# A change to a kernel

A Trainium2 kernel in raw Bass. Each change is traced through the code before it is run; then its result is given, and at the end why.

## The inputs

From the reference program:

~~~python
D_MODEL = 2048
BATCH = 1
SEQ = 512
DEPTH = 2
DEC_BATCH = 8
DEC_SEQ = 16
PAST_LEN = 128
CHUNK = 64
PLE_DIM = 256
POOL_W = 1024
POOL_WINDOWS = (2, 4, 8, 16)
POOL_GROUPS = len(POOL_WINDOWS)
POOL_GW = POOL_W // POOL_GROUPS
POOL_HIST = max(POOL_WINDOWS) - 1
RET_HEADS = 4
RET_DK = 256
RET_DV = 256
RET_W = RET_HEADS * RET_DV
MIX_W = POOL_W + RET_W
IN_W = 2 * POOL_W + 2 * RET_HEADS * RET_DK + 2 * RET_W
ROPE_BASE = 10000.0
EPS = 1e-6
GN_EPS = 1e-5
kernel_name = 'hymba_pool_retnet_streaming_step'
_drawn_inputs = setup_inputs
def setup_inputs(seed: int = 0) -> dict:
    key = jax.random.key(seed)
    ks = jax.random.split(key, 20)
    f32 = jnp.float32
    nrm = lambda k, s, sc: jax.random.normal(k, s, f32) * sc
    return {
        'x_prompt': nrm(ks[0], (BATCH, SEQ, D_MODEL), 1.0),
        'x_sample': nrm(ks[1], (DEC_BATCH, DEC_SEQ, D_MODEL), 1.0),
        'p_prompt': nrm(ks[2], (DEPTH, BATCH, SEQ, PLE_DIM), 1.0),
        'p_sample': nrm(ks[3], (DEPTH, DEC_BATCH, DEC_SEQ, PLE_DIM), 1.0),
        'state_pool': nrm(ks[4], (DEPTH, DEC_BATCH, POOL_HIST, POOL_W), 1.0),
        'state_ret': nrm(ks[5], (DEPTH, DEC_BATCH, RET_HEADS, RET_DK, RET_DV), 0.1),
        'g_mix': 1.0 + nrm(ks[6], (DEPTH, D_MODEL), 0.02),
        'w_in': nrm(ks[7], (DEPTH, D_MODEL, IN_W), D_MODEL ** -0.5),
        'w_pool': nrm(ks[8], (DEPTH, POOL_GROUPS, POOL_GW, POOL_GW), POOL_GW ** -0.5),
        'pool_scale': 1.0 + nrm(ks[9], (DEPTH, POOL_W), 0.02),
        'g_gn': 1.0 + nrm(ks[10], (DEPTH, RET_W), 0.02),
        'w_out': nrm(ks[11], (DEPTH, MIX_W, D_MODEL), MIX_W ** -0.5),
        'g_ple': 1.0 + nrm(ks[12], (DEPTH, D_MODEL), 0.02),
        'w_pg': nrm(ks[13], (DEPTH, D_MODEL, D_MODEL), D_MODEL ** -0.5),
        'w_ple': nrm(ks[14], (DEPTH, PLE_DIM, D_MODEL), PLE_DIM ** -0.5),
        'g_final': 1.0 + nrm(ks[15], (D_MODEL,), 0.02),
    }
def setup_inputs(seed=0):
    import zlib
    import numpy as np
    out = dict(_drawn_inputs(seed))
    spreads = {}
    factors = {'pool_scale': 6.807, 'g_gn': 6.091, 'g_ple': 8.0, 'g_final': 2.746}
    for name, (base, spread) in spreads.items():
        noise = np.random.default_rng([zlib.crc32(name.encode()), seed]).standard_normal(out[name].shape)
        drawn = base * np.exp(spread * noise) if base else spread * noise
        out[name] = __import__('jax').numpy.asarray(drawn.astype(out[name].dtype))
    for name, factor in factors.items():
        out[name] = (out[name] * factor).astype(out[name].dtype)
    return out
~~~

## The kernel

This version passes the check below. Parts that the changes do not touch are left out, as marked.

~~~python
from contextlib import ExitStack
import concourse.bass as bass
from concourse import mybir
F32 = mybir.dt.float32
F32R = mybir.dt.float32r
ALU = mybir.AluOpType
ACT = mybir.ActivationFunctionType
P = 128
D = 2048
DEPTH = 2
NPT = 4
NP = NPT * P
NT = NPT + 1
TOK = NT * P
SB, SL = 8, 16
HEADS = 4
DH = 256
# ... lines 18 to 21 left out
NW = 512
KT = D // P
PAIRS = KT // 2
EPS, GN_EPS = 1e-6, 1e-5
RET0 = HEADS * DH
G_OUT = D // NW
KINDS = ("uq", "kv", "gt") * HEADS + ("out",) * G_OUT + ("pg",) * G_OUT
G_LAYER = len(KINDS)
SEGMENTS = {"uq": slice(0, 3, 2), "kv": slice(3, 5), "gt": slice(1, 6, 4)}
Q_OUT, Q_PG = HEADS * 3, HEADS * 3 + G_OUT
K_PLAIN = tuple(range(KT))
K_OUT = (0, 1, 2, 3, 4, 5, 8, 9, 10, 11, 12, 13, 6, 7, 14, 15)
K_PG = (0, 1, 2, 3, 4, 5, 8, 9, 10, 11, 6, 7, 12, 13, 14, 15)
ORDERS = (K_PG, K_OUT, K_PG)
def order_of(q):
    n = q % G_LAYER
    return K_PG if n == 0 or n >= Q_PG else K_OUT if n >= Q_OUT else K_PLAIN
# ... lines 39 to 45 left out
    return out
# ... lines 47 to 68 stand in the diff
EMPTIED = emptied()
UNIT = side_units()
def ready(*key):
    return UNIT[key] + 1
def freed(*key):
    return UNIT[key] + 3
def count(q, t):
    return EMPTIED[q, t][1]
# ... lines 77 to 81 left out
C_VP = C_D2 + NT
# ... lines 83 to 85 left out
PC = (0, KT, 2 * KT)
PC_LAYER = 3 * KT
PC_FIN = DEPTH * PC_LAYER
STREAMS = (0, 4, 2, 6, 1, 5, 3, 7)
BLOCK = 2 * SL
STACK = 3 * SL
STACK_BASE = 64
STACK_ROWS = STACK_BASE + STACK
X_GROUPS = ((0, 1), (1, 2), (2, 3), (3, 4), (4, 8), (8, 12), (12, 16))
# ... lines 95 to 100 stand in the diff
        def sb(name, shape, dt=F32):
# ... lines 102 to 108 left out
        def sem(name):
            return ctx.enter_context(nc.semaphore(name))
        HT = sb("HT", [P, KT, NP])
        HS = sb("HS", [P, D])
        Ahi = sb("Ahi", [P, KT, TOK], F32R)
        Alo = sb("Alo", [P, KT, TOK], F32R)
# ... lines 115 to 117 left out
        Z = sb("Z", [P, NT, NW])
        qT, pT_hi = shared(("qT", [P, 2, TOK], F32), ("pT_hi", [P, 2, TOK], F32R))
        kT, pT_lo = shared(("kT", [P, 2, TOK], F32), ("pT_lo", [P, 2, TOK], F32R))
        ST = sb("ST", [P, NT, P])
        Sp = sb("Sp", [P, 2, DH])
        vd = sb("vd", [P, 2, DH])
        XF, X = shared(("XF", [P, 4, NW], F32), ("X", [P, 4, NW], F32R))
# ... lines 125 to 131 left out
        ident = sb("ident", [P, P])
        ones = sb("ones", [P, P])
        par = sb("par", [P, PC_FIN + KT])
# ... lines 135 to 151 left out
        pT = XF[:].rearrange("p a n -> p (a n)")[:, 0:2 * TOK].rearrange("p (c n) -> p c n", c=2)
# ... lines 153 to 161 left out
        def o_tokens(h):
            return HT[:, HEADS * 2 + 2 * h:HEADS * 2 + 2 * h + 2].rearrange("p a n -> p (a n)") \
                .rearrange("p (t c) -> p t c", t=NPT)
# ... lines 165 to 170 stand in the diff
                k = K_PG[2 * p - 4]
                return Ahi[:, k:k + 2, 0:NP], Alo[:, k:k + 2, 0:NP]
            return Whi[:, p % 2], Wlo[:, p % 2]
        def pairs_in(q, s):
            if q == DEPTH * G_LAYER - 1 and s >= 10:
                return {10: (PAIRS - 2,), 11: (PAIRS - 1,)}.get(s, ())
            return (s // 2 + 1,) if s % 2 == 0 else ()
        kv_parts = nc.dram_tensor("kv_parts", [P, 3, NW], F32, kind="Internal").ap()
# ... lines 179 to 184 stand in the diff
        w_landed = [sem("w_landed0"), sem("w_landed1")]
        w_hi, w_lo, w_used = sem("w_hi"), sem("w_lo"), sem("w_used")
        xs_first = sem("xs_first")
        w_first, first_w, first_hi, first_lo = (sem(n) for n in ("w_first", "first_w", "first_hi", "first_lo"))
# ... lines 189 to 195 stand in the diff
        head_in, upool_out, x_zeroed = sem("head_in"), sem("upool_out"), sem("x_zeroed")
        zeros_out, x_cleared = sem("zeros_out"), sem("x_cleared")
        s_in = [sem(f"s_in{j}") for j in range(4)]
        s_out = [sem(f"s_out{j}") for j in range(4)]
        sp_out = sem("sp_out")
# ... lines 201 to 205 left out
        o_norm, silu_done, mix_done, hs_mix = sem("o_norm"), sem("silu_done"), sem("mix_done"), sem("hs_mix")
        hres_out, res_in = sem("hres_out"), sem("res_in")
        p_in, p_high, p_low = sem("p_in"), sem("p_high"), sem("p_low")
        wple_in, wple_high, wple_low = sem("wple_in"), sem("wple_high"), sem("wple_low")
        sig_done, gated, h_new = sem("sig_done"), sem("gated"), sem("h_new")
# ... lines 211 to 228 left out
        def settle(e):
            e.sem_inc(settled, 1)
# ... lines 231 to 277 left out
        def _(po):
# ... lines 279 to 289 left out
            po.dma_start(ident[:], a["c_ident"]).then_inc(ident_in, 16)
            po.wait_ge(a_lo, 13)
            po.dma_start(rope[:], a["c_rope"]).then_inc(rope_in, 16)
            po.wait_ge(zeroed, 3)
            def rsqrt(n):
# ... lines 295 to 311 stand in the diff
                    po.dma_start(zeros, X[0:STACK_BASE, :, 0:DH].bitcast(F32)).then_inc(zeros_out, 16)
                rsqrt(2 * l + 1)
                settle(po)
                for h in range(HEADS):
                    hh = l * HEADS + h
                    q = l * G_LAYER + 3 * h
                    if hh:
# ... lines 319 to 324 stand in the diff
                    def load_state(b, n):
                        if 2 * hh + n:
# ... lines 327 to 329 left out
                            settle(po)
                        po.dma_start(Ss[:, b % 4], st_v[l, STREAMS[b], h]).then_inc(s_in[b % 4], 16)
                    def store_state(b):
# ... lines 333 to 340 stand in the diff
                    po.wait_ge(acc_out["A"], count(q, NPT))
                    settle(po)
# ... lines 343 to 347 left out
                    po.wait_ge(side_free, freed("map", l, h, 1))
                    settle(po)
                    for rows, cols in ((slice(0, STACK_BASE), slice(DH, NW)), (slice(STACK, STACK_BASE), slice(0, DH)),
# ... lines 351 to 360 stand in the diff
                    po.wait_ge(gn_in, hh + 1)
                    settle(po)
# ... lines 363 to 389 stand in the diff
            po.wait_ge(ssq_done, 2 * DEPTH * G_OUT + 3)
            settle(po)
            nc.gpsimd.tensor_tensor(HS[:, 0:D // 2], HS[:, 0:D // 2], gfin_lo, ALU.mult).then_inc(gmul_done, 1)
# ... lines 393 to 411 left out
        def _(ac):
# ... lines 413 to 427 left out
            def conv_hi(c, i):
                l, part = divmod(c, 3)
                k = ORDERS[part][i]
                scale = par[:, l * PC_LAYER + PC[part] + k:][:, 0:1]
# ... lines 432 to 434 left out
                else:
                    last_q = l * G_LAYER + (0, Q_OUT, Q_PG)[part] - 1
                    ac.wait_ge(w_used, last_q * PAIRS + order_of(last_q).index(k) // 2 + 3)
                    if part == 0:
                        ac.wait_ge(h_new, H_NEW * (l - 1) + (k // 4 * 2 + 1 if k < 12 else 6 + k - 11))
# ... lines 440 to 456 stand in the diff
                    for p in pairs_in(q, s):
                        hi(q * PAIRS + p)
                    jobs(s)
# ... lines 460 to 490 left out
            nc.scalar.activation(Whi[:, 0, 1], raw[:, 0, 1], ACT.Copy).then_inc(w_hi, 1)
            conv_hi(0, 1)
            for l in range(DEPTH):
# ... lines 494 to 500 stand in the diff
                        ac.wait_ge(a_lo, KT)
                    for t in (2, 3):
                        empty(q, t, Z[:, t])
                    empty(q, NPT, Z[:, NPT], scale=rstd[:, NPT:NT])
                def kv_and_gates(h, extra=lambda s: None):
# ... lines 506 to 583 left out
                def first_jobs(s):
# ... lines 585 to 608 left out
                                square_sample(0, g)
# ... lines 610 to 617 stand in the diff
                        if s == 15:
                            load_table(2 * l + 1, ACT.Silu)
                stream(l * G_LAYER, first_jobs)
# ... lines 621 to 626 left out
                def last_gate_jobs(s):
                    if 2 <= s < 8:
# ... lines 629 to 639 stand in the diff
                    if s == 12:
                        ac.wait_ge(p_in, 16 * (l + 1))
                        ac.wait_ge(os_ready, HEADS * (l + 1))
                        nc.scalar.activation(pT_hi[:], pT, ACT.Copy).then_inc(p_high, 1)
                def later_out_jobs(s, g):
                    if s == 3:
                        ac.wait_ge(acc_out["V"], count(l * G_LAYER + Q_OUT + g - 1, NPT))
                        ac.wait_ge(hs_mix, HEADS * (l + 1))
                    squares(2 * l + 1, g - 1, s, 3)
                    if g == G_OUT - 1:
                        if 2 <= s < 12:
# ... lines 651 to 658 stand in the diff
                def split_wple(g):
                    ac.wait_ge(wple_in, (l * G_OUT + g + 1) * 16)
                    if g:
                        ac.wait_ge(side_ready, ready("ple", l, g - 1, NT - 1))
                    else:
                        ac.wait_ge(p_low, l + 1)
                    nc.scalar.activation(wple_hi, wple, ACT.Copy).then_inc(wple_high, 1)
# ... lines 666 to 672 stand in the diff
                    squares(2 * l + 1, G_OUT - 1, s, 3)
# ... lines 674 to 677 left out
                def later_pg_jobs(s, g):
# ... lines 679 to 684 left out
                    if g == G_OUT - 1 and l + 1 == DEPTH:
                        for k in {9: (0,), 10: (1,), 11: (2,)}.get(s, ()):
                            ac.wait_ge(sq_done, 2 * DEPTH * KT + 12)
                            nc.scalar.activation(HT[:, k], HT[:, k], ACT.Copy,
                                                 scale=par[:, PC_FIN + k:PC_FIN + k + 1]).then_inc(g_done, 1)
# ... lines 690 to 697 stand in the diff
                        if q == DEPTH * G_LAYER - 1 and t == NPT - 1:
                            left, right = slice(0, NP // 2), slice(NP // 2, NP)
# ... lines 700 to 734 left out
        def _(ve):
# ... lines 736 to 754 left out
            def residue(out, whole, k, col, lead):
                return nc.vector.scalar_tensor_tensor(out=out, in0=whole, scalar=par[:, col + k:col + k + 1],
                                                      in1=lead.bitcast(F32), op0=ALU.mult, op1=ALU.subtract)
            def conv_lo(c, i):
                l, part = divmod(c, 3)
                k, col = ORDERS[part][i], l * PC_LAYER + PC[part]
                ve.wait_ge(a_hi, c * KT + i + 1)
                if c == 0:
# ... lines 763 to 774 stand in the diff
                        lo(q * PAIRS + p)
                    jobs(s)
            def evac(key, write):
                ve.wait_ge(side_ready, ready(*key))
# ... lines 779 to 824 left out
                nc.vector.tensor_tensor(out, acc[:, t], rstd_row[:], ALU.mult).then_inc(acc_out["V"], 1)
# ... lines 826 to 838 left out
            for l in range(DEPTH):
                def first_jobs(s):
# ... lines 841 to 849 left out
                            add_square(0, 2 * s - 7)
# ... lines 851 to 858 stand in the diff
                        mean_square(2 * l)
                    if s == 13:
                        diagonals(2 * l)
                    if s == 14:
                        rstd_rows(2 * l)
                        ve.wait_ge(cs_in, 16 * (l + 1))
                        nc.vector.tensor_tensor(cs[:], cs[:], rstd_row[:].unsqueeze(1).to_broadcast([P, 2, NP]),
                                                ALU.mult).then_inc(cs_scaled, 1)
                def heads_uq(h):
# ... lines 868 to 881 stand in the diff
                    ve.wait_ge(rope_in, 16)
                def kv_and_gates(h, extra=lambda s: None):
                    hh, q = l * HEADS + h, l * G_LAYER + 3 * h + 1
                    out_cols = slice(RET0 + h * DH, RET0 + (h + 1) * DH)
                    oT = o_tokens(h)
                    u = Z[:, 0:2]
                    sums = [u] + [wide[j % 2] for j in range(h + 1)]
                    def double(j):
                        d, src, dst = 2 ** j, sums[j], sums[j + 1]
# ... lines 891 to 981 left out
                    def finish_norm():
# ... lines 983 to 985 left out
                        for t in (NPT, *range(NPT)):
                            o = oT[:, t] if t < NPT else HS[:, out_cols]
                            last = nc.vector.tensor_scalar(o, o, mv[:, t, 0:1], gr[:, t:t + 1],
# ... lines 989 to 994 stand in the diff
                            evac(("k", l, h, 0), copy(kT[:, 0, 0:NP]))
                            evac(("k", l, h, 1), copy(kT[:, 1, 0:NP]))
# ... lines 997 to 1005 left out
                            evac(("sc", l, h, 0), lambda bank: nc.vector.tensor_tensor(
                                ST[:, 0:NPT], bank.rearrange("p (c n) -> p c n", c=NPT),
                                head[:, C_MASKP:C_MASKP + P].unsqueeze(1).to_broadcast([P, NPT, P]), ALU.mult))
                        if s == 6:
                            evac(("sc", l, h, 1), lambda bank: nc.vector.tensor_tensor(
                                ST[:, NPT], bank[:, 0:P], head[:, C_MASKS:C_MASKS + P], ALU.mult))
# ... lines 1012 to 1052 left out
                def last_gate_jobs(s):
                    if 2 <= s < 8:
# ... lines 1055 to 1062 stand in the diff
                    ve.wait_ge(res_in, (l * G_OUT + g + 1) * 32)
                    for t in range(NT):
                        if t < NPT:
                            ve.wait_ge(acc_ready, q * NPT + t + 1)
                        else:
                            ve.wait_ge(w_used, q * PAIRS + PAIRS + 2)
# ... lines 1069 to 1094 stand in the diff
                    stream(l * G_LAYER + Q_OUT + g, lambda s: later_out_jobs(s, g))
# ... lines 1096 to 1156 left out
                def add_ple(g):
                    ve.wait_ge(gated, (l * G_OUT + g + 1) * NT)
                    tiles, cols = HT[:, 4 * g:4 * g + 4], HS[:, g * NW:(g + 1) * NW]
                    nc.vector.tensor_tensor(tiles, tiles, Z[:, 0:NPT], ALU.add).then_inc(h_new, 1)
                    nc.vector.tensor_tensor(cols, cols, Z[:, NPT], ALU.add).then_inc(h_new, 1)
# ... lines 1162 to 1169 stand in the diff
                        split_wple(0)
# ... lines 1171 to 1178 left out
                def later_pg_jobs(s, g):
# ... lines 1180 to 1183 left out
                    if s == 3:
                        ve.wait_ge(h_new, H_NEW * l + 2 * g)
                    if s % 2 and 3 <= s <= 11:
# ... lines 1187 to 1197 stand in the diff
                    stream(l * G_LAYER + Q_PG + g, lambda s: later_pg_jobs(s, g))
# ... lines 1199 to 1236 left out
        def _(pe):
# ... lines 1238 to 1243 left out
            def stream(q, jobs=lambda s: None, first_of=None, tail=lambda s: None):
                ks, flipped = order_of(q), KINDS[q % G_LAYER] != "kv"
                def tile(s, t):
                    k = ks[s]
                    p, kk = divmod(s, 2)
                    if s == 0 and q:
                        e, n = EMPTIED[q - 1, t]
                        pe.wait_ge(acc_out[e], n)
                    if q == 0 and s == 0:
                        pe.wait_ge(a_lo, 1)
# ... lines 1254 to 1260 stand in the diff
                    if flipped and t < NPT:
                        cols = slice(t * P, (t + 1) * P)
                        mm(acc[:, t], hi[:, cols], Ahi[:, k, 0:NP], first, False)
# ... lines 1264 to 1320 left out
                    tile(KT - 1, t)
# ... lines 1322 to 1332 stand in the diff
                    pe.wait_ge(zeroed, 3)
                bank = unit("sum", nn)
# ... lines 1335 to 1337 left out
            def last_sums(i):
# ... lines 1339 to 1346 left out
                part = (sqacc, *last_sq[2:])[i]
# ... lines 1348 to 1352 left out
                if i == 2:
                    last.then_inc(side_ready, 1)
            def rows(nn):
                bank = unit("row", nn)
                pe.wait_ge(diag_done, nn + 1)
# ... lines 1358 to 1384 stand in the diff
                        r = SB * HIST
                        for ch in range(2):
                            out, cols = bank[:, ch * P:(ch + 1) * P], slice(ch * P, (ch + 1) * P)
# ... lines 1388 to 1390 left out
                    def pool_map(i):
                        bank = unit("map", l, h, i)
                        for c in range(2):
                            if i < 2:
                                cols = slice(i * P, (i + 1) * P)
# ... lines 1396 to 1475 left out
                    def gate_jobs(s):
# ... lines 1477 to 1510 left out
                        if s == 13:
                            output(3)
# ... lines 1513 to 1540 stand in the diff
                        first, last = c == 0, c == 1
                        if i < NPT:
                            cols = slice(i * P, (i + 1) * P)
# ... lines 1544 to 1546 left out
                        else:
                            mm(bank, pT_hi[:, c, NP:TOK], wple_hi[:, c], first, False)
                            mm(bank, pT_hi[:, c, NP:TOK], wple_lo[:, c], False, False)
# ... lines 1550 to 1559 stand in the diff
                        pe.wait_ge(wple_low, l * G_OUT + 1)
# ... lines 1561 to 1566 left out
                def later_pg_jobs(s, g):
                    if s == 3:
# ... lines 1569 to 1576 stand in the diff
                bank = unit("row", 2 * DEPTH)
                pe.wait_ge(rstd_done, 2 * DEPTH + 1)
                pe.wait_ge(acc_out["V"], count(DEPTH * G_LAYER - 1, 0))
# ... lines 1580 to 1630 left out
        rows = np.concatenate([np.asarray(prompt)[..., 0, :, :],
                               np.asarray(sample).reshape(*sample.shape[:-3], SB * SL, sample.shape[-1])], axis=-2)
# ... lines 1633 to 1637 left out
    p_t = columns(inputs["p_prompt"], inputs["p_sample"])
    layers = np.stack([scales("g_mix"), scales("pool_scale", "g_gn"), scales("g_ple")], axis=1)
    par = np.concatenate([layers.reshape(DEPTH * 3 * KT, P), np.asarray(inputs["g_final"]).reshape(KT, P)], axis=0).T
# ... lines 1641 to 1660 left out
~~~

## The check

Each version is built for the chip and then run in the instruction-level simulator with its race detector on. The run must end, and the outputs must be finite and agree with the reference within bounds. A version can fail by a data race, a semaphore race, a deadlock, NaN or inf, wrong values, a read of memory that it has not written, or a refusal by the build. The simulator fills memory that was never written with NaN and refuses most reads of bytes that still belong to an earlier tile.

## Change 1, to the kernel above

~~~diff
--- before.py
+++ after.py
@@ -47,22 +47,17 @@
 def side_units():
     u = []
     for l in range(DEPTH):
-        u += [("s", l, 0, j) for j in (1, 2, 3)] if l else []
         u += [("sum", 2 * l), ("row", 2 * l)]
         for h in range(HEADS):
-            u += [("ot", l, h - 1, 0), ("ot", l, h - 1, 1)] if h else []
             u += [("band", l, h), ("map", l, h, 0), ("map", l, h, 1), ("map", l, h, 2), ("qs", l, h)]
             u += [("k", l, h, i) for i in range(3)] + [("sc", l, h, 0), ("sc", l, h, 1)]
-            u += [("o", l, h, 0), ("d", l, h, 0)] + ([("s", l, 1, 0)] if h == HEADS - 1 else [])
+            u += [("o", l, h, 0), ("d", l, h, 0)]
             u += [("ds", l, h, b) for b in range(4)]
             u += [("o", l, h, 1), ("d", l, h, 1), ("o", l, h, 2), ("d", l, h, 2), ("ds", l, h, 4)]
             u += [("o", l, h, 3), ("d", l, h, 3)] + [("ds", l, h, b) for b in range(5, 8)]
-        u += [("s", l, 1, 1), ("ot", l, 3, 0), ("ot", l, 3, 1), ("s", l, 1, 2), ("s", l, 1, 3)]
-        u += [("s", l, 2, j) for j in range(4)]
         u += [("sum", 2 * l + 1), ("ple", l, 0, 0), ("row", 2 * l + 1)] + [("ple", l, 0, i) for i in range(1, NT)]
         for g in range(1, G_OUT):
             u += [("ple", l, g, i) for i in range(NT)]
-        u += [("s", l + 1, 0, 0)] if l + 1 < DEPTH else []
     u += [("sum", 2 * DEPTH), ("row", 2 * DEPTH)]
     assert len(set(u)) == len(u)
     return {key: i for i, key in enumerate(u)}
@@ -95,6 +90,15 @@
 H_NEW = 2 * (G_OUT - 1) + NT
 Y_POOL = 3
 HALF_S = (D - NW) // 2
+TURNED = {0: ((0, 1, 2, 3), (4, 5, 8, 9), (6, 7, 10, 11), (12, 13, 14, 15)),
+          1: ((0, 1, 2, 3), (4, 5, 8, 9), (10, 11, 12, 13), (6, 7, 14, 15)),
+          2: ((0, 1, 2, 3), (4, 5, 8, 9), (6, 7, 10, 11), (12, 13, 14, 15))}
+QD = P // 4
+def turn(l, part, j):
+    return (3 * l + part - 1) * 4 + j + 1
+def kept_until(l, part, j):
+    last_q = l * G_LAYER + (0, Q_OUT, Q_PG)[part] - 1
+    return last_q * PAIRS + max(order_of(last_q).index(k) for k in TURNED[part][j]) // 2 + 3
 UPOOL = 16 * (SB + 1)
 def build(nc, a):
     with ExitStack() as ctx:
@@ -165,6 +169,16 @@
         acc = psum("acc", [P, NT, NW])
         side = psum("side", [P, 2, NW])
         osb = psum("osb", [P, NW])
+        def turn_src(l, part, j):
+            if part != 1:
+                return vd[:].rearrange("p a b -> p (a b)")
+            return HT[:, KT - 2] if j < 3 else kT[:].rearrange("p a n -> p (a n)")[:, 0:NW]
+        def turn_dst(part):
+            return (kT[:].rearrange("p a n -> p (a n)")[:, NW:2 * NW] if part == 1
+                    else Sp[:].rearrange("p a b -> p (a b)"))
+        def turned_tile(part, m):
+            return turn_dst(part).rearrange("p (i m b) -> p i m b", i=4, m=4)[:, :, m]
+        o_src, o_dst = XF[:, 0:2], XF[:, 2:4]
         def w_parts(m):
             p = m % PAIRS
             if m // PAIRS == DEPTH * G_LAYER - 1 and 2 <= p < PAIRS - 2:
@@ -179,6 +193,8 @@
         zeros = nc.dram_tensor("zeros", [STACK_BASE, SB // 2, DH], F32, kind="Internal").ap()
         hresT = nc.dram_tensor("h_residual_t", [P, KT, NP], F32, kind="Internal").ap()
         hresS = nc.dram_tensor("h_residual_s", [P, D], F32, kind="Internal").ap()
+        turnS = nc.dram_tensor("turned_s", [4, 4, QD, 4, P], F32, kind="Internal").ap()
+        turnO = nc.dram_tensor("turned_o", [8, QD, 4, P], F32, kind="Internal").ap()
         tables, settled, zeroed = sem("tables"), sem("settled"), sem("zeroed")
         par_in, ident_in, hs_in, rope_in, cs_in = (sem(n) for n in ("par_in", "ident_in", "hs_in", "rope_in", "cs_in"))
         x_in = [sem(f"x_in{c}") for c in range(len(X_GROUPS))]
@@ -189,7 +205,9 @@
         acc_ready = sem("acc_ready")
         acc_out = {"A": sem("acc_out_a"), "V": sem("acc_out_v")}
         side_ready, side_free = sem("side_ready"), sem("side_free")
-        a_hi, a_lo, t_high = sem("a_hi"), sem("a_lo"), sem("t_high")
+        a_hi, a_lo, t_high, t_low = sem("a_hi"), sem("a_lo"), sem("t_high"), sem("t_low")
+        t_turned, t_written, t_back = sem("t_turned"), sem("t_written"), sem("t_back")
+        o_turned, o_written, o_back, o_taken = (sem(n) for n in ("o_turned", "o_written", "o_back", "o_taken"))
         sq_done, sq_added, ssq_done = sem("sq_done"), sem("sq_added"), sem("ssq_done")
         ms_done, rstd_done, diag_done = sem("ms_done"), sem("rstd_done"), sem("diag_done")
         cs_scaled, rot_done, q_rot, pooled = sem("cs_scaled"), sem("rot_done"), sem("q_rot"), sem("pooled")
@@ -295,17 +313,41 @@
                 po.wait_ge(ms_done, n)
                 settle(po)
                 nc.gpsimd.tensor_tensor(rstd[:], ms[:], mhalf[:], ALU.pow).then_inc(rstd_done, 1)
+            def keep_residual(l, c):
+                po.wait_ge(h_new, H_NEW * l + (2 * c + 1 if c < G_OUT - 1 else H_NEW))
+                settle(po)
+                k = slice(4 * c, 4 * c + 4)
+                po.dma_start(hresT[:, k], HT[:, k]).then_inc(hres_out, 16)
+            def write_turned(l, part, j):
+                po.wait_ge(t_turned, turn(l, part, j))
+                settle(po)
+                src = turn_src(l, part, j)
+                for i in range(4):
+                    rows = src[i * QD:(i + 1) * QD].rearrange("a (j c) -> a j c", j=4)
+                    po.dma_start(turnS[j, :, :, i].rearrange("j a c -> a j c"), rows).then_inc(t_written, 16)
+            def read_turned(l, part, j):
+                po.wait_ge(t_written, 64 * turn(l, part, j))
+                if turn(l, part, j) > 1:
+                    po.wait_ge(t_low, turn(l, part, j) - 1)
+                po.dma_start(turn_dst(part), turnS[j].rearrange("j a i c -> (j a) (i c)")).then_inc(t_back, 16)
+            def exchange_outputs(hh):
+                po.wait_ge(o_turned, 2 * hh + 2)
+                settle(po)
+                for i in range(4):
+                    rows = o_src[i * QD:(i + 1) * QD].rearrange("a n (j c) -> a (n j) c", j=4)
+                    po.dma_start(turnO[:, :, i].rearrange("j a c -> a j c"), rows).then_inc(o_written, 16)
+                po.wait_ge(o_written, 64 * (hh + 1))
+                po.dma_start(o_dst, turnO.rearrange("(n j) a i c -> (j a) n (i c)", n=2)).then_inc(o_back, 16)
             for l in range(DEPTH):
                 if l:
-                    for c in range(G_OUT):
-                        po.wait_ge(h_new, H_NEW * (l - 1) + (2 * c + 1 if c < G_OUT - 1 else H_NEW))
-                        settle(po)
-                        k = slice(4 * c, 4 * c + 4)
-                        po.dma_start(hresT[:, k], HT[:, k]).then_inc(hres_out, 16)
+                    keep_residual(l - 1, G_OUT - 1)
                     po.dma_start(hresS, HS[:]).then_inc(hres_out, 16)
                     po.wait_ge(q_rot, HEADS * l)
                     settle(po)
                 po.dma_start(cs[:], a["c_cs"]).then_inc(cs_in, 16)
+                if l:
+                    write_turned(l, 0, 3)
+                    read_turned(l, 0, 3)
                 if l == 0:
                     po.wait_ge(x_cleared, 1)
                     settle(po)
@@ -319,6 +361,8 @@
                         po.wait_ge(hs_mix, hh)
                         po.wait_ge(sp_out, 16 * hh)
                         settle(po)
+                    if l and not h:
+                        po.wait_ge(t_low, turn(l, 0, 3))
                     po.dma_start(head[:], a["c_head"][h]).then_inc(head_in, 16)
                     po.dma_start(wpool[:], w_pool_v[l, h]).then_inc(head_in, 16)
                     po.dma_start(hist[0:SB * HIST, :], hist_v[l, :, h * DH:(h + 1) * DH]).then_inc(head_in, 16)
@@ -333,8 +377,13 @@
                         po.wait_ge(side_free, freed("ds", l, h, b // 2 * 2 + 1))
                         settle(po)
                         po.dma_start(nst_v[l, STREAMS[b], h], Ss[:, b % 4]).then_inc(s_out[b % 4], 16)
+                    if h:
+                        exchange_outputs(hh - 1)
                     for b in range(4):
                         load_state(b, 0)
+                    if h == HEADS - 1:
+                        for j in range(3):
+                            write_turned(l, 1, j)
                     po.wait_ge(acc_out["V"], count(q, 1))
                     settle(po)
                     po.dma_start(a["new_pool_prompt_t"][l, h], Z[:, 0:2, NP - HIST:NP]).then_inc(upool_out, 16)
@@ -351,10 +400,15 @@
                                        (slice(STACK_BASE, STACK_ROWS), slice(0, DH))):
                         po.dma_start(X[rows, :, cols].bitcast(F32), zeros[0:rows.stop - rows.start]) \
                             .then_inc(x_zeroed, 16)
+                    if h == HEADS - 1:
+                        po.wait_ge(side_free, freed("sc", l, h, 1))
+                        read_turned(l, 1, 0)
                     for b in range(4):
                         store_state(b)
                     for b in range(4, 8):
                         load_state(b, 1)
+                    if h == HEADS - 1:
+                        read_turned(l, 1, 1)
                     po.wait_ge(side_free, freed("d", l, h, NPT - 1))
                     settle(po)
                     po.dma_start(nsp_v[l, 0, h], Sp[:]).then_inc(sp_out, 16)
@@ -363,27 +417,48 @@
                     nc.gpsimd.tensor_tensor(gp[:], gv[:], mhalf[:], ALU.pow).then_inc(gn_pow, 1)
                     for b in range(4, 8):
                         store_state(b)
-                po.dma_start(pT, a["p_t"][:, l]).then_inc(p_in, 16)
+                read_turned(l, 1, 2)
+                exchange_outputs(l * HEADS + HEADS - 1)
+                write_turned(l, 1, 3)
                 if l:
                     po.wait_ge(hres_out, 16 * (G_OUT + 1))
                 for g in range(G_OUT):
                     if g:
                         po.wait_ge(acc_out["V"], count(l * G_LAYER + Q_OUT + g - 1, NPT))
                     else:
-                        po.wait_ge(side_free, freed("ot", l, HEADS - 1, 1))
+                        po.wait_ge(o_taken, 2 * HEADS * (l + 1))
                     settle(po)
                     k = slice(4 * g, 4 * g + 4)
                     po.dma_start(Z[:, 0:NPT], hresT[:, k] if l else a["x_t"][:, k, 0:NP]).then_inc(res_in, 16)
                     po.dma_start(Z[:, NPT], (hresS if l else xs_v)[:, g * NW:(g + 1) * NW]).then_inc(res_in, 16)
+                    if g == 0:
+                        po.dma_start(pT, a["p_t"][:, l]).then_inc(p_in, 16)
+                        read_turned(l, 1, 3)
+                    if g == 1:
+                        write_turned(l, 2, 0)
+                        read_turned(l, 2, 0)
+                write_turned(l, 2, 1)
+                read_turned(l, 2, 1)
                 for j in range(2):
                     po.wait_ge(s_out[j], 32 * HEADS * (l + 1))
                 settle(po)
                 po.dma_start(wple, w_ple_v[l, :, :, 0:NW]).then_inc(wple_in, 16)
+                for j in (2, 3):
+                    write_turned(l, 2, j)
+                    read_turned(l, 2, j)
                 rsqrt(2 * l + 2)
                 for g in range(1, G_OUT):
                     po.wait_ge(wple_low, l * G_OUT + g)
                     settle(po)
                     po.dma_start(wple, w_ple_v[l, :, :, g * NW:(g + 1) * NW]).then_inc(wple_in, 16)
+                if l + 1 < DEPTH:
+                    keep_residual(l, 0)
+                    keep_residual(l, 1)
+                    for j in range(3):
+                        if j == 1:
+                            keep_residual(l, 2)
+                        write_turned(l + 1, 0, j)
+                        read_turned(l + 1, 0, j)
             for dst, cols in ((gfin_lo, slice(0, D // 2)), (gfin_hi, slice(D // 2, D))):
                 po.dma_start(dst, a["g_final"][cols].partition_broadcast(P)).then_inc(gfin_in, 16)
             po.wait_ge(gfin_in, 32)
@@ -440,17 +515,17 @@
                     elif part == 1 and k < 2 * HEADS:
                         ac.wait_ge(mix_done, l * 2 * HEADS + k + 1)
                     elif part == 1:
-                        ac.wait_ge(side_free, freed("ot", l, k // 2 - HEADS, k % 2))
+                        ac.wait_ge(o_taken, 2 * HEADS * l + k - 2 * HEADS + 1)
                     else:
                         ac.wait_ge(acc_out["V"], count(l * G_LAYER + Q_OUT + k // 4, k % 4))
                 nc.scalar.activation(Ahi[:, k, 0:NP], HT[:, k], ACT.Copy, scale=scale).then_inc(a_hi, 1)
             def t_hi(l, part, j):
-                ac.wait_ge(side_ready, ready("s", l, part, j))
-                bank = side[:, UNIT["s", l, part, j] % 2]
-                for i, k in enumerate(ORDERS[part][4 * j:4 * j + 4]):
+                ac.wait_ge(t_back, 16 * turn(l, part, j))
+                ac.wait_ge(w_used, kept_until(l, part, j))
+                for m, k in enumerate(TURNED[part][j]):
                     col = l * PC_LAYER + PC[part] + k
-                    last = nc.scalar.activation(Ahi[:, k, NP:TOK], bank[:, i * P:(i + 1) * P], ACT.Copy,
-                                                scale=par[:, col:col + 1])
+                    last = nc.scalar.activation(Ahi[:, k, NP:TOK].rearrange("p (i b) -> p i b", i=4),
+                                                turned_tile(part, m), ACT.Copy, scale=par[:, col:col + 1])
                 last.then_inc(t_high, 1)
             def stream(q, jobs=lambda s: None):
                 for s in range(KT):
@@ -494,7 +569,7 @@
                 def heads_uq(h):
                     q = l * G_LAYER + 3 * h
                     if h:
-                        ac.wait_ge(side_free, freed("ot", l, h - 1, 1))
+                        ac.wait_ge(o_taken, 2 * (l * HEADS + h))
                     elif l:
                         ac.wait_ge(h_new, H_NEW * l)
                     else:
@@ -610,8 +685,8 @@
                     else:
                         if s < 4:
                             conv_hi(3 * l, 12 + s)
-                        for j in {0: (1,), 2: (2,), 5: (3,)}.get(s, ()):
-                            t_hi(l, 0, j)
+                        if s == 6:
+                            t_hi(l, 0, 3)
                         if s == 4:
                             ac.wait_ge(gated, l * G_OUT * NT)
                         squares(2 * l, G_OUT - 1, s, 4)
@@ -629,11 +704,11 @@
                         conv_hi(3 * l + 1, s - 2)
                     if 10 <= s < 13:
                         conv_hi(3 * l + 1, s - 4)
-                    if s == 7:
-                        t_hi(l, 1, 0)
+                    for j in {10: (0,), 14: (1,)}.get(s, ()):
+                        t_hi(l, 1, j)
                 kv_and_gates(HEADS - 1, last_gate_jobs)
                 def out_jobs(s):
-                    for j in {0: (1,), 4: (2,), 9: (3,)}.get(s, ()):
+                    for j in {3: (2,), 9: (3,)}.get(s, ()):
                         t_hi(l, 1, j)
                     for i in {0: (9,), 1: (10,), 2: (11,), 3: (12,), 5: (13,), 7: (14,), 8: (15,)}.get(s, ()):
                         conv_hi(3 * l + 1, i)
@@ -651,8 +726,8 @@
                             conv_hi(3 * l + 2, s - 2)
                         if s >= 14:
                             conv_hi(3 * l + 2, s - 4)
-                        if s == 13:
-                            t_hi(l, 2, 0)
+                        for j in {5: (0,), 10: (1,)}.get(s, ()):
+                            t_hi(l, 2, j)
                 stream(l * G_LAYER + Q_OUT, out_jobs)
                 for g in range(1, G_OUT):
                     stream(l * G_LAYER + Q_OUT + g, lambda s: later_out_jobs(s, g))
@@ -666,7 +741,7 @@
                 def pg_jobs(s):
                     if s < 4:
                         conv_hi(3 * l + 2, 12 + s)
-                    for j in {0: (1,), 2: (2,), 5: (3,)}.get(s, ()):
+                    for j in {1: (2,), 6: (3,)}.get(s, ()):
                         t_hi(l, 2, j)
                     if s == 3:
                         ac.wait_ge(acc_out["V"], count(l * G_LAYER + Q_PG - 1, NPT))
@@ -690,8 +765,8 @@
                     if g == G_OUT - 1 and l + 1 < DEPTH:
                         if 2 <= s < 14:
                             conv_hi(3 * l + 3, s - 2)
-                        if s == 13:
-                            t_hi(l + 1, 0, 0)
+                        for j in {6: (0,), 10: (1,), 14: (2,)}.get(s, ()):
+                            t_hi(l + 1, 0, j)
                 def gates(g):
                     q, n = l * G_LAYER + Q_PG + g, (l * G_OUT + g) * NT
                     for t in range(NPT):
@@ -763,12 +838,33 @@
                     residue(Alo[:, k, NP:TOK], xs[:, k], k, col, Ahi[:, k, NP:TOK])
                 residue(Alo[:, k, 0:NP], HT[:, k], k, col, Ahi[:, k, 0:NP]).then_inc(a_lo, 1)
             def t_lo(l, part, j):
-                ve.wait_ge(t_high, (3 * l + part - 1) * 4 + j + 1)
-                bank = side[:, UNIT["s", l, part, j] % 2]
-                for i, k in enumerate(ORDERS[part][4 * j:4 * j + 4]):
-                    last = residue(Alo[:, k, NP:TOK], bank[:, i * P:(i + 1) * P], k, l * PC_LAYER + PC[part],
-                                   Ahi[:, k, NP:TOK])
-                last.then_inc(side_free, 1)
+                ve.wait_ge(t_high, turn(l, part, j))
+                for m, k in enumerate(TURNED[part][j]):
+                    last = residue(Alo[:, k, NP:TOK].rearrange("p (i b) -> p i b", i=4), turned_tile(part, m), k,
+                                   l * PC_LAYER + PC[part], Ahi[:, k, NP:TOK].rearrange("p (i b) -> p i b", i=4))
+                last.then_inc(t_low, 1)
+            def turn_blocks(l, part, j):
+                if part == 1:
+                    ve.wait_ge(hs_mix, l * HEADS + (HEADS if j == 3 else 3))
+                elif part == 2:
+                    ve.wait_ge(acc_out["V"], count(l * G_LAYER + Q_OUT + max(TURNED[2][j]) // 4, NPT))
+                else:
+                    ve.wait_ge(h_new, H_NEW * (l - 1) + (2 * (max(TURNED[0][j]) // 4 + 1) if j < 3 else H_NEW))
+                if turn(l, part, j) > 1:
+                    ve.wait_ge(t_written, 64 * (turn(l, part, j) - 1))
+                tiles = TURNED[part][j]
+                out = turn_src(l, part, j).rearrange("p (j m b) -> p m j b", j=4, m=4)
+                for m in (0, 2):
+                    cols = slice(tiles[m] * P, (tiles[m] + 2) * P)
+                    last = nc.vector.transpose(out[:, m:m + 2],
+                                               HS[:, cols].rearrange("p (m j b) -> p m j b", m=2, j=4))
+                last.then_inc(t_turned, 1)
+            def turn_output_blocks(l, h):
+                ve.wait_ge(o_norm, l * HEADS + h + 1)
+                for n in range(2):
+                    nc.vector.transpose(o_src[:, n].rearrange("p (j t b) -> p t j b", j=4, t=4),
+                                        o_tokens(h)[:, :, n * P:(n + 1) * P].rearrange("p t (j b) -> p t j b", j=4)) \
+                        .then_inc(o_turned, 1)
             def stream(q, jobs=lambda s: None):
                 for s in range(KT):
                     for p in pairs_in(q, s):
@@ -851,8 +947,10 @@
                     else:
                         if s < 4:
                             conv_lo(3 * l, 12 + s)
-                        for j in {0: (1,), 2: (2,), 5: (3,)}.get(s, ()):
-                            t_lo(l, 0, j)
+                        if s == 1:
+                            turn_blocks(l, 0, 3)
+                        if s == 6:
+                            t_lo(l, 0, 3)
                         if 4 <= s < 8:
                             add_square(2 * l, 8 + s)
                     if s == 12:
@@ -868,14 +966,20 @@
                     q = l * G_LAYER + 3 * h
                     for t in range(2):
                         scaled(q, t, Z[:, t])
-                def turned_output(h, s):
-                    if s == 2:
-                        hh = l * HEADS + h
-                        ve.wait_ge(side_ready, ready("ot", l, h, 1))
+                def turned_output(h, s, taken=7):
+                    hh = l * HEADS + h
+                    if s == 1:
+                        turn_output_blocks(l, h)
+                    if s == taken:
+                        ve.wait_ge(o_back, 16 * (hh + 1))
                         for i in range(2):
                             ve.wait_ge(silu_done, hh * NPT + 2 + i + 1)
-                            nc.vector.tensor_tensor(HT[:, 2 * HEADS + 2 * h + i], side[:, UNIT["ot", l, h, i] % 2],
-                                                    Z[:, 2 + i], ALU.mult).then_inc(side_free, 1)
+                            nc.vector.tensor_tensor(
+                                HT[:, 2 * HEADS + 2 * h + i].rearrange("p (t i b) -> p t i b", t=4, i=4),
+                                o_dst[:, i].rearrange("p (i t b) -> p t i b", i=4, t=4),
+                                Z[:, 2 + i].rearrange("p (t i b) -> p t i b", t=4, i=4), ALU.mult).then_inc(o_taken, 1)
+                    if h == HEADS - 2 and s in (4, 6, 8):
+                        turn_blocks(l, 1, s // 2 - 2)
                 stream(l * G_LAYER, first_jobs)
                 heads_uq(0)
                 if l == 0:
@@ -989,6 +1093,8 @@
                                                            ALU.subtract, ALU.mult)
                         last.then_inc(o_norm, 1)
                     def gate_jobs(s):
+                        if h == HEADS - 1 and s == 0:
+                            ve.wait_ge(t_written, 64 * turn(l, 1, 2))
                         for t in {0: (0, 1), 1: (2, 3), 2: (4,)}.get(s, ()):
                             rotate(hh * (NT + 1) + 1 + t, t, 0, q)
                         if s == 3:
@@ -1055,8 +1161,8 @@
                         conv_lo(3 * l + 1, s - 2)
                     if 10 <= s < 13:
                         conv_lo(3 * l + 1, s - 4)
-                    if s == 7:
-                        t_lo(l, 1, 0)
+                    for j in {10: (0,), 14: (1,)}.get(s, ()):
+                        t_lo(l, 1, j)
                 kv_and_gates(HEADS - 1, last_gate_jobs)
                 def add_residual(g):
                     q = l * G_LAYER + Q_OUT + g
@@ -1069,26 +1175,33 @@
                         out = HT[:, 4 * g + t] if t < NPT else HS[:, g * NW:(g + 1) * NW]
                         nc.vector.tensor_tensor(out, acc[:, t], Z[:, t], ALU.add).then_inc(acc_out["V"], 1)
                 def out_jobs(s):
-                    for j in {0: (1,), 4: (2,), 9: (3,)}.get(s, ()):
+                    turned_output(HEADS - 1, s, taken=5)
+                    if s == 2:
+                        turn_blocks(l, 1, 3)
+                    for j in {3: (2,), 9: (3,)}.get(s, ()):
                         t_lo(l, 1, j)
-                    turned_output(HEADS - 1, s)
                     for i in {0: (9,), 1: (10,), 2: (11,), 3: (12,), 5: (13,), 7: (14,), 8: (15,)}.get(s, ()):
                         conv_lo(3 * l + 1, i)
                     if s == 12:
                         ve.wait_ge(p_high, l + 1)
+                        ve.wait_ge(t_low, turn(l, 1, 3))
                         nc.vector.tensor_tensor(pT_lo[:], pT, pT_hi[:].bitcast(F32), ALU.subtract).then_inc(p_low, 1)
                 def later_out_jobs(s, g):
                     if g == 1 and s == 3:
                         ve.wait_ge(s_out[2], 32 * HEADS * (l + 1))
                     if 3 <= s < 7:
                         add_square(2 * l + 1, 4 * (g - 1) + s - 3)
+                    if g == 1 and s == 8:
+                        turn_blocks(l, 2, 0)
                     if g == G_OUT - 1:
+                        if s in (3, 6):
+                            turn_blocks(l, 2, s // 3)
                         if 2 <= s < 12:
                             conv_lo(3 * l + 2, s - 2)
                         if s >= 14:
                             conv_lo(3 * l + 2, s - 4)
-                        if s == 13:
-                            t_lo(l, 2, 0)
+                        for j in {5: (0,), 10: (1,)}.get(s, ()):
+                            t_lo(l, 2, j)
                 stream(l * G_LAYER + Q_OUT, out_jobs)
                 add_residual(0)
                 for g in range(1, G_OUT):
@@ -1162,8 +1275,10 @@
                 def pg_jobs(s):
                     if s < 4:
                         conv_lo(3 * l + 2, 12 + s)
-                    for j in {0: (1,), 2: (2,), 5: (3,)}.get(s, ()):
+                    for j in {1: (2,), 6: (3,)}.get(s, ()):
                         t_lo(l, 2, j)
+                    if s == 1:
+                        turn_blocks(l, 2, 3)
                     if 3 <= s < 7:
                         add_square(2 * l + 1, 9 + s)
                     if s == 8:
@@ -1187,11 +1302,15 @@
                         ple(g, s // 2 - 1)
                     if 4 <= s < 8:
                         add_square(2 * l + 2, 4 * (g - 1) + s - 4)
+                    if g == 2 and l + 1 < DEPTH and s == 8:
+                        turn_blocks(l + 1, 0, 0)
                     if g == G_OUT - 1 and l + 1 < DEPTH:
+                        if s in (3, 6):
+                            turn_blocks(l + 1, 0, s // 3)
                         if 2 <= s < 14:
                             conv_lo(3 * l + 3, s - 2)
-                        if s == 13:
-                            t_lo(l + 1, 0, 0)
+                        for j in {6: (0,), 10: (1,), 14: (2,)}.get(s, ()):
+                            t_lo(l + 1, 0, j)
                 stream(l * G_LAYER + Q_PG, pg_jobs)
                 gate_ple(0)
                 for g in range(1, G_OUT):
@@ -1254,7 +1373,7 @@
                     elif first_of and t == 0:
                         pe.wait_ge(a_lo, (first_of[0] * 3 + first_of[1]) * KT + s + 1)
                     if first_of and first_of != (0, 0) and t == NPT and s % 4 == 0:
-                        pe.wait_ge(side_free, freed("s", *first_of, s // 4))
+                        pe.wait_ge(t_low, turn(*first_of, s // 4))
                     last_q = q == DEPTH * G_LAYER - 1
                     hi, lo = (part[:, kk] for part in w_parts(q * PAIRS + p))
                     first, last = s == 0, s == KT - 1
@@ -1322,11 +1441,6 @@
             def unit(*key):
                 pe.wait_ge(side_free, UNIT[key] + 1)
                 return side[:, UNIT[key] % 2]
-            def turn_sample(l, part, j):
-                bank = unit("s", l, part, j)
-                for i, k in enumerate(ORDERS[part][4 * j:4 * j + 4]):
-                    last = nc.tensor.transpose(bank[:, i * P:(i + 1) * P], HS[:, k * P:(k + 1) * P], ident[:])
-                last.then_inc(side_ready, 1)
             def sums(nn):
                 pe.wait_ge(sq_added, nn * KT + KT)
                 if nn == 0:
@@ -1358,27 +1472,12 @@
                 mm(bank, ones[:], diag.rearrange("p t n -> p (t n)")).then_inc(side_ready, 1)
             for l in range(DEPTH):
                 def first_jobs(s):
-                    if l:
-                        for j in {0: (1,), 2: (2,), 5: (3,)}.get(s, ()):
-                            if j == 3:
-                                pe.wait_ge(h_new, H_NEW * l)
-                            turn_sample(l, 0, j)
                     if s == 12:
                         sums(2 * l)
                     if s == 14:
                         rows(2 * l)
-                def turn_output(h, s):
-                    if s == 2:
-                        pe.wait_ge(o_norm, l * HEADS + h + 1)
-                        oT = o_tokens(h)
-                        for i in range(2):
-                            bank = unit("ot", l, h, i)
-                            for t in range(NPT):
-                                last = nc.tensor.transpose(bank[:, t * P:(t + 1) * P], oT[:, t, i * P:(i + 1) * P],
-                                                           ident[:])
-                            last.then_inc(side_ready, 1)
                 stream(l * G_LAYER, first_jobs, first_of=(l, 0))
-                def kv_and_gates(h, extra=lambda s: None):
+                def kv_and_gates(h):
                     hh, q = l * HEADS + h, l * G_LAYER + 3 * h + 1
                     def band():
                         bank = unit("band", l, h)
@@ -1513,28 +1612,14 @@
                             update(3)
                         for b in {13: (5,), 14: (6, 7)}.get(s, ()):
                             stream_update(b)
-                        extra(s)
                     stream(q + 1, gate_jobs)
                 for h in range(HEADS - 1):
                     kv_and_gates(h)
-                    stream(l * G_LAYER + 3 * h + 3, lambda s: turn_output(h, s))
-                def last_gate_jobs(s):
-                    if s == 7:
-                        turn_sample(l, 1, 0)
-                kv_and_gates(HEADS - 1, last_gate_jobs)
-                def out_jobs(s):
-                    for j in {0: (1,), 4: (2,), 9: (3,)}.get(s, ()):
-                        if j == 3:
-                            pe.wait_ge(hs_mix, (l + 1) * HEADS)
-                        turn_sample(l, 1, j)
-                    turn_output(HEADS - 1, s)
-                stream(l * G_LAYER + Q_OUT, out_jobs, first_of=(l, 1))
-                for g in range(1, G_OUT - 1):
+                    stream(l * G_LAYER + 3 * h + 3)
+                kv_and_gates(HEADS - 1)
+                stream(l * G_LAYER + Q_OUT, first_of=(l, 1))
+                for g in range(1, G_OUT):
                     stream(l * G_LAYER + Q_OUT + g)
-                def last_out_jobs(s):
-                    if s == 13:
-                        turn_sample(l, 2, 0)
-                stream(l * G_LAYER + Q_PG - 1, last_out_jobs)
                 def ple(g, i):
                     bank = unit("ple", l, g, i)
                     for c in range(2):
@@ -1550,10 +1635,6 @@
                             done = mm(bank, pT_lo[:, c, NP:TOK], wple_hi[:, c], False, last)
                     done.then_inc(side_ready, 1)
                 def pg_jobs(s):
-                    for j in {0: (1,), 2: (2,), 5: (3,)}.get(s, ()):
-                        if j == 3:
-                            pe.wait_ge(acc_out["V"], count(l * G_LAYER + Q_PG - 1, NPT))
-                        turn_sample(l, 2, j)
                     if s == 8:
                         sums(2 * l + 1)
                     if s == 9:
@@ -1569,8 +1650,6 @@
                         pe.wait_ge(wple_low, l * G_OUT + g + 1)
                     if s % 2 and 3 <= s <= 11:
                         ple(g, s // 2 - 1)
-                    if g == G_OUT - 1 and l + 1 < DEPTH and s == 13:
-                        turn_sample(l + 1, 0, 0)
                 for g in range(1, G_OUT if l + 1 < DEPTH else G_OUT - 1):
                     stream(l * G_LAYER + Q_PG + g, lambda s: later_pg_jobs(s, g))
             def last_rows():
~~~

### Trace

1. Diff in order.
- `side_units` drops the "s" and "ot" units, so all later PSUM `side` slots renumber.
- `TURNED`, `turn` and `kept_until` are new. `turn_src` is `vd`, `HT[:, KT-2]` or the first 512 floats of `kT`; `turn_dst` is `kT` floats 512..1023 or `Sp`; `o_src`/`o_dst` are the halves of `XF`.
- DRAM `turnS`, `turnO` and semaphores t_low, t_turned, t_written, t_back, o_turned, o_written, o_back, o_taken are new.
- GPSIMD gains `keep_residual`, `write_turned`, `read_turned`, `exchange_outputs` and moves the `pT` load.
- ScalarE: `t_hi` reads `turned_tile`; the "ot" waits become o_taken.
- VectorE gains `turn_blocks` and `turn_output_blocks`; `t_lo` increments t_low.
- TensorE loses `turn_sample` and `turn_output`, and waits t_low.

2. Side ring. `unit` waits `UNIT[key] + 1`, `ready` is +1 and `freed` is +3, all computed from the table. Every dropped key loses its producer, its evacuation and its waits together: `turn_sample`, `turn_output`, the `t_lo` side_free increment and the "ot" increment. The sequence ds 7 of head h, then band of h+1, is consistent on all engines.

3. Index maths. Block (i; m, j) transposed gives partition 32i+c and columns (j, m, b). The write puts it at `turnS[j]`[j][c][i][m*32+b]. The read "(j a) (i c)" gives partition 32j+c and free (i, m, b), so `turned_tile` yields token 32i+b. The outputs use (j, t, b) per n, and `o_dst` read as "p (i t b)" gives token t*128+32i+b, which matches the view of `HT`. Values come out right.

4. Tile groups. K_OUT by fours is (0-3), (4,5,8,9), (10-13), (6,7,14,15), equal to `TURNED[1]`. K_PG is (0-3), (4,5,8,9), (10,11,6,7), (12-15), the same sets as `TURNED[0]` and `TURNED[2]`. So the TensorE wait at `s % 4 == 0` covers its four tiles.

5. Is t_written met by the wrong DMAs? The Trainium skill's DMA page warns that two DMAs in flight on one semaphore can fill the count early. `turn_blocks` waits `64 * (turn - 1)` before t_turned rises, and `write_turned` waits t_turned, so the next four DMAs cannot start before the previous four have all counted. Turn 1 has no predecessor. `exchange_outputs` waits its full 64*(hh+1) itself. Closed.

6. Deadlock, head 3. GPSIMD does exchange(2), loads 0..3, then writes (1,0..2). VectorE supplies o_turned at s=1 and t_turned at s=4, 6, 8 of that uq stream; its s=7 needs o_back, already issued. Then read (1,0) after "sc" 1, stores, loads 4..7, and read (1,1) needs t_low of (1,0), produced at gates s=10. Nothing after that read on GPSIMD is visibly needed before s=10. Read (1,2) needs gates s=14; out s=3 uses it. Exchange(3) needs out s=1; VectorE takes at s=5. Write (1,3) needs s=2, and its read needs t_low at s=3; s=9 uses it. No cycle. The place of the hs_mix increment is left out.

7. Deadlock, later parts. Part 2: j=0 turned at g=1 s=8, j=1 and 2 at g=3 s=3 and 6; t_low(2,0) at s=5 lets read (2,1) go, then t_low(2,1) at s=10 lets read (2,2) go. At pg s=1, `t_lo` 2 precedes `turn_blocks(l, 2, 3)`. Next layer, g=3 s=6: `turn_blocks` 2 waits for the write of 1, which stands before the read that needs t_low of 0; no cycle.

8. Overwritten activations. `kept_until` takes the largest position: (1,1) has tile 9, pair 4, giving last_q*8+7, reached before ScalarE's s=14 weight conversion of a pair two ahead. Closed.

9. `XF`. Head h's `o_src` is written at the next uq stream, head 3's at the out stream. `pT` lands only after `o_taken >= 2*HEADS*(l+1)`, and o_written and o_back precede that. The zero fills for the next head cover rows 0..63 columns 256..511, rows 48..63 and 64..111 columns 0..255; the rest of the stack is data. Clobbering `XF` is repaired each head.

10. `HT[:, 14]` is also `o_tokens(3)`. `ve.wait_ge(t_written, 64 * turn(l, 1, 2))` at gates s=0 protects it, provided head 3's output evacuation is in the gate jobs; those lines are left out. `kT` 512..1023 is overwritten after "sc" 1 is freed, and `pT_lo` waits t_low(1,3). `vd` is protected by the t_written wait in `turn_blocks` on VectorE, and on ScalarE by t_written reaching it through t_back.

11. `Sp` as destination of part 2. Who else still holds it? GPSIMD issues `po.dma_start(nsp_v[l, 0, h], Sp[:]).then_inc(sp_out, 16)`, a DMA reading `Sp`. For head 3 of layer 0 this brings sp_out to 64. Then `read_turned(0, 2, 0)`, turn 5, writes `Sp`. Its waits are `t_written >= 320` and `t_low >= 4`; neither counts sp_out.

12. Is there a wait in between? The printed waits on GPSIMD are gn_in, "ds" frees, t_low, o_turned, o_written, t_turned, o_taken and acc_out, then t_written again. sp_out appears only as `po.wait_ge(sp_out, 16 * hh)` under `if hh`; hh=4 comes with the next layer, after the four part-2 reads into `Sp`. The old code put nothing of this kind into `Sp` there, so it needed no such wait.

13. Does the shared queue order them? The Trainium skill's DMA page says nothing orders DMAs across the 16 engines, and the ordering an author has is the completion semaphore. Within one queue of one engine a later descriptor's completion implies earlier reads ended, but these two copies have different shapes and may put a partition on different engines. The `wple` load into the freed state slots does wait s_out on the same queue, so the kernel's own habit is an explicit wait. The access stands unordered on the printed lines, although the store normally ends long before.

14. The other part: part 0 into `Sp` follows part 2, and head loads wait `t_low` of (l,0,3) and sp_out, so head 0 of layer 1 is safe. `keep_residual` keeps the hres_out order and total of 5.

15. Ranking: layout, counts and progress hold. The one open place is the `Sp` store of head 3 against the write by `read_turned(l, 2, 0)`, with sp_out not awaited. A happens-before detector would report a data race; one that treats the queue as ordered, or an unseen sp_out wait, would let it pass. The forecast is a data race, with moderate confidence.

Verdict before the run: it fails with a data race (chance of passing: 45 in 100).

### Result

The version passed the check. It also gave the right result on a Trainium2 chip.

## Why change 1 passed

A near version failed with a data race:

~~~text
RaceCondition: Single-core race (core 0)
WRITE(pT_lo) without proper synchronization with prior op READ(kT) which is DVE instruction #589, but this WRITE is only synchronized with DVE instructions through #587.
Prior Instruction I-5571 : DVE TensorScalarPtr wait:S[t_high]>=4 out=[dt.float32r@Alo_set+4352:[[10240, 128], [1, 128]]] in=[dt.float32@kT_set+512:[[1280, 128], [128, 4], [1, 32]], dt.float32@par_set+22:[[112, 128], [1, 1]], dt.float32@Ahi_set+4352:[[10240, 128], [1, 128]]] op0=AluOpType.mult reverse0=False op1=AluOpType.subtract reverse1=False apply_transpose=False is_tensor_scalar_addr=False is_scalar_tensor_tensor=True is_tensor_tensor_scan=False negate_second_output=False 
[cut]
~~~

From that version to this one:

~~~diff
--- before.py
+++ after.py
@@ -1185,4 +1185,5 @@
                     if s == 12:
                         ve.wait_ge(p_high, l + 1)
+                        ve.wait_ge(t_low, turn(l, 1, 3))
                         nc.vector.tensor_tensor(pT_lo[:], pT, pT_hi[:].bitcast(F32), ALU.subtract).then_inc(p_low, 1)
                 def later_out_jobs(s, g):
@@ -1477,5 +1478,5 @@
                         rows(2 * l)
                 stream(l * G_LAYER, first_jobs, first_of=(l, 0))
-                def kv_and_gates(h, extra=lambda s: None):
+                def kv_and_gates(h):
                     hh, q = l * HEADS + h, l * G_LAYER + 3 * h + 1
                     def band():
@@ -1612,5 +1613,4 @@
                         for b in {13: (5,), 14: (6, 7)}.get(s, ()):
                             stream_update(b)
-                        extra(s)
                     stream(q + 1, gate_jobs)
                 for h in range(HEADS - 1):
~~~

The tightest reuse is `kT`. It holds the turned destination for part 1, the turned source of that part's last group (`j` of 3) and, through `shared`, is also `pT_lo`. `t_lo(l, 1, 3)` at out s=9 reads floats 512..1023, and at s=12 VectorE writes all 1280 floats of `pT_lo`. `p_high` counts ScalarE's work and does not cover these VectorE reads. The added `ve.wait_ge(t_low, turn(l, 1, 3))` waits on the increment carried by the last of the four residues.

The near version lacks that line, and its message names the pair. The prior reader waits `t_high>=4`, which is turn(0, 1, 3) = 4. It reads `kT_set+512` and uses `par_set+22`, which is 16 + tile 6, the first of (6, 7, 14, 15). The pT_lo write was synchronised only through DVE #587, while the read is #589. The rule comes from the message: program order on VectorE did not order the write after the read. The other two hunks only drop an empty callback.

The `Sp` store feared by the trace was not reported. Both copies are on the GPSIMD queue with 128 partitions of `Sp` leading, so likely each partition stays on one engine. No printed `sp_out` wait lies between, and no run shows which rule cleared the pair.

The trace in hindsight. Step 13 went wrong: "these two copies have different shapes and may put a partition on different engines". That was not checked. `Sp[:]` has 128 partitions, and `turn_dst(part)` with source "(j a) (i c)" also has 128 rows. By the Trainium skill's DMA page a 128-partition copy normally takes all 16 engines, so the partition-to-engine map is likely the same for both; the DRAM view `nsp_v`, which also decides it, is not printed. On one engine's queue the skill says descriptors start in order, and that when a later one completes, an earlier one has finished reading. That favours the write after the read here, although it promises only completed reads at that later completion, not that an explicit wait is needless. Step 13 also took the kernel's habit of waiting on s_out as evidence, which it is not. Step 15's forecast of a data race rested on this one pair, and the run reported none.

Step 11's count is right: turn 5, t_written 320, t_low 4. Step 10 named the t_low(1,3) wait in passing without explaining why VectorE needs it against itself; that was the tight place.

To carry over. When a change parks new data in a buffer shared under another name, check the last reader against the next writer even on one engine, and look for a wait or an explicit drain that covers that reader. Before calling an earlier DMA's read and a later DMA's write on one queue unordered, compare the slowest dims of both access patterns of each, which fix how many engines it uses.
